# A change to a kernel

A Trainium2 kernel in raw Bass. Each change is traced through the code before it is run; then its result is given, and at the end why.

## The inputs

From the reference program:

~~~python
D_MODEL = 1024
BATCH = 1
SEQ = 128
DEPTH = 2
DEC_BATCH = 1
DEC_SEQ = 256
PAST_LEN = 128
GRID_W = 64
N_MIXERS = 2
N_CONV_LAYERS = (DEPTH + 1) // 2
N_MLA_LAYERS = DEPTH // 2
N_MOD = 6
CONV_WIDTH = 31
CONV_PAD = CONV_WIDTH // 2
N_HEADS = 16
QK_NOPE_DIM = 128
ROPE_DIM = 64
QK_HEAD_DIM = QK_NOPE_DIM + ROPE_DIM
V_HEAD_DIM = 128
Q_LORA_RANK = 512
KV_LORA_RANK = 256
AXIS_ROPE_DIM = ROPE_DIM // 2
ROPE_BASE = 10000.0
Q_BLOCK = 128
D_FF = 2816
N_EXPERTS = 8
TOP_K = 2
D_FF_EXPERT = 1536
EPS = 1e-6
F32 = jnp.float32
kernel_name = 'hybrid_conv_mla_diffusion_step'
_drawn_inputs = setup_inputs
def setup_inputs(seed: int = 0) -> dict:
    key = jax.random.key(seed)
    ks = iter(jax.random.split(key, 48))
    D = D_MODEL
    NC = N_CONV_LAYERS
    NM = N_MLA_LAYERS
    def w(shape, fan_in, mult=1.0):
        return jax.random.normal(next(ks), shape, F32) * (mult * fan_in ** -0.5)
    def gain(shape):
        return 1.0 + 0.1 * jax.random.normal(next(ks), shape, F32)
    def bias(shape):
        return 0.02 * jax.random.normal(next(ks), shape, F32)
    def nrm(shape):
        return jax.random.normal(next(ks), shape, F32)
    return {
        'x_prompt': nrm((BATCH, SEQ, D)),
        'x_sample': nrm((DEC_BATCH, DEC_SEQ, D)),
        'c': nrm((DEC_BATCH, D)),
        'cache_ckv': nrm((DEC_BATCH, NM, PAST_LEN, KV_LORA_RANK)),
        'cache_krope': nrm((DEC_BATCH, NM, PAST_LEN, ROPE_DIM)),
        'c_ctx': nrm((D,)),
        'ada_w': w((DEPTH, D, N_MOD * D), D, 0.5),
        'ada_b': bias((DEPTH, N_MOD * D)),
        'norm1_g': gain((DEPTH, D)),
        'norm2_g': gain((DEPTH, D)),
        'conv_pw1': w((NC, D, 2 * D), D),
        'conv_dw': w((NC, CONV_WIDTH, D), CONV_WIDTH),
        'conv_dw_b': bias((NC, D)),
        'conv_ln_g': gain((NC, D)),
        'conv_ln_b': bias((NC, D)),
        'conv_pw2': w((NC, D, D), D),
        'ffn_w1': w((NC, D, D_FF), D),
        'ffn_w3': w((NC, D, D_FF), D),
        'ffn_w2': w((NC, D_FF, D), D_FF),
        'mla_wdq': w((NM, D, Q_LORA_RANK), D),
        'mla_q_norm_g': gain((NM, Q_LORA_RANK)),
        'mla_wuq': w((NM, Q_LORA_RANK, N_HEADS * QK_HEAD_DIM), Q_LORA_RANK),
        'mla_wdkv': w((NM, D, KV_LORA_RANK + ROPE_DIM), D),
        'mla_kv_norm_g': gain((NM, KV_LORA_RANK)),
        'mla_wukv': w((NM, KV_LORA_RANK, N_HEADS * (QK_NOPE_DIM + V_HEAD_DIM)), KV_LORA_RANK),
        'mla_q_qk_g': gain((NM, QK_HEAD_DIM)),
        'mla_k_qk_g': gain((NM, QK_HEAD_DIM)),
        'mla_wo': w((NM, N_HEADS * V_HEAD_DIM, D), N_HEADS * V_HEAD_DIM),
        'moe_router': w((NM, D, N_EXPERTS), D),
        'moe_w1': w((NM, N_EXPERTS, D, D_FF_EXPERT), D),
        'moe_w3': w((NM, N_EXPERTS, D, D_FF_EXPERT), D),
        'moe_w2': w((NM, N_EXPERTS, D_FF_EXPERT, D), D_FF_EXPERT),
    }
def setup_inputs(seed=0):
    import zlib
    import numpy as np
    out = dict(_drawn_inputs(seed))
    spreads = {}
    factors = {'cache_ckv': 3.126,
     'cache_krope': 4.005,
     'conv_dw_b': 3.602,
     'conv_ln_b': 5.497,
     'mla_q_norm_g': 5.183,
     'mla_q_qk_g': 4.236,
     'mla_k_qk_g': 7.446}
    for name, (base, spread) in spreads.items():
        noise = np.random.default_rng([zlib.crc32(name.encode()), seed]).standard_normal(out[name].shape)
        drawn = base * np.exp(spread * noise) if base else spread * noise
        out[name] = __import__('jax').numpy.asarray(drawn.astype(out[name].dtype))
    for name, factor in factors.items():
        out[name] = (out[name] * factor).astype(out[name].dtype)
    return out
~~~

## The kernel

This version passes the check below. Parts that the changes do not touch are left out, as marked.

~~~python
import numpy as np
from contextlib import ExitStack
import concourse.bass as bass
from concourse import mybir
# ... lines 5 to 10 stand in the diff
ds = bass.ds
P = 128
# ... lines 13 to 15 left out
TOP_K = 2
# ... lines 17 to 24 left out
class Steps:
    def __init__(self, eng, sem):
        self.eng, self.sem, self.n, self.loop = eng, sem, 0, None
    def __call__(self, ins):
        ins.then_inc(self.sem, 1)
        self.n += 1
        self.eng.wait_ge(self.sem, at(self.n, self.loop))
    def begin(self, reg, per):
        self.loop, self.first, self.per = (reg, per), self.n, per
    def end(self, turns):
        assert self.n - self.first == self.per, (self.n - self.first, self.per)
        self.loop, self.n = None, self.first + self.per * turns
def hybrid_conv_mla_diffusion_step(nc, d, out):
    DEPTH, D, _ = d["ada_w"].shape
    DK = D // P
    NP_TOK = d["x_prompt"].shape[1]
    NS_TOK = d["x_sample"].shape[1]
    T = NP_TOK + NS_TOK
    TC = T // P
    PAST = d["cache_ckv"].shape[2]
    CW = d["conv_dw"].shape[1]
# ... lines 46 to 56 left out
    NE = d["moe_router"].shape[2]
# ... lines 58 to 60 left out
    NX = (TOP_K * T - 1) // P
# ... lines 62 to 72 left out
    GRP = MLA + 4
    NPAIR = NH // 2
    MOE = GRP + 3 * NPAIR
# ... lines 76 to 85 left out
    with ctx:
        def sb(name, shape, dt=F32):
            return ctx.enter_context(nc.sbuf_tensor(name, shape, dt))
        def share(name, *groups):
            made, most = [], 0
            for group in groups:
                with ExitStack() as s:
                    made.append([s.enter_context(nc.sbuf_tensor(n, shape, dt)) for n, shape, dt in group])
                most = max(most, sum(-(-int(np.prod(shape[1:])) * 4 // 64) * 16 for _, shape, _ in group))
            sb(name, [P, most])
            return made
# ... lines 97 to 100 left out
        ident = sb("ident", [P, P])
        ones = sb("ones", [P, P])
        vT = sb("vT", [P, 64])
        modv = sb("modv", [P, DEPTH, 2, 4, DK])
        modA = sb("modA", [P, DEPTH, 2, 2, DK])
        st = sb("st", [P, 64])
        nr = sb("nr", [P, 3, 16])
        nri = sb("nri", [P, 2, 16], I32)
# ... lines 109 to 115 stand in the diff
             ("cqTh", [P, 4, T], F32R), ("ckTl", [P, 2, KC * P], F32R), ("cqTl", [P, 4, T], F32R)],
# ... lines 117 to 123 stand in the diff
            [("v", [P, DK, CV], F32)],
            [("k_sb", [P, KC, 2, P], F32), ("v_sb", [P, 2, KC, 2, P], F32)])
        (hf,), (diag,), (yacc,), (cqf, ckv) = share(
# ... lines 127 to 151 left out
        ps = ctx.enter_context(nc.psum_tensor("ps", [P, 8, 512], F32))
# ... lines 153 to 164 left out
        def sem(name):
            if name not in named:
                named[name] = ctx.enter_context(nc.semaphore(name))
            return named[name]
# ... lines 169 to 185 left out
        def load(sp, s, src, view, loop=None):
# ... lines 187 to 202 left out
        def make_lo(eng, s, loop=None):
            eng.wait_ge(hi_made, at(split_no(s) + 1, loop))
            free_parts(eng, s, loop)
            eng.tensor_tensor(wl[:, split_no(s) % HL, :], raw[:, s % RAW, :], wh[:, split_no(s) % HL, :],
                              ALU.subtract).then_inc(lo_made, 1)
# ... lines 208 to 217 left out
        def rsqrt(step, dst, src, n, shape=None):
# ... lines 219 to 276 left out
        def norm_dve_rows(dve, step, q, y, ready):
            def inverse(c):
                dve.wait_ge(sem("rooted"), ROOTED.index(q) * TC + c + 1)
                dve.reciprocal(st[:, 4 + c:5 + c], st[:, 20 + c:21 + c]).then_inc(sem("rstd"), 1)
# ... lines 281 to 292 left out
        def norm_pe_rows(pe, q, banks):
# ... lines 294 to 298 left out
            for j in range(4):
                pe.transpose(ps[:, banks[j], 2 * P:3 * P], xn[:, 2, j * P:(j + 1) * P], ident[:, :]).then_inc(sem("turned"), 1)
# ... lines 301 to 325 left out
        def split_block(dve, q, made, per, j):
# ... lines 327 to 329 left out
            dve.tensor_tensor(hTl[:, j, :], hf[:, j, :], hTh[:, j, :], ALU.subtract).then_inc(sem(q + "_h_lo"), 1)
# ... lines 331 to 336 left out
        def _(sp):
            def load_ada(s, layer, n):
# ... lines 339 to 344 stand in the diff
                for i in range(2):
# ... lines 346 to 354 left out
            w1, w3 = (d[n][0].rearrange("(k p) n -> p k n", p=P) for n in ("ffn_w1", "ffn_w3"))
            w2 = d["ffn_w2"][0].rearrange("(k p) n -> p k n", p=P)
# ... lines 357 to 413 left out
            sp.wait_ge(sem("tab_ready"), 1)
# ... lines 415 to 427 left out
        def _(pool):
            pool.memset(ident[:, :], 0.0).then_inc(sem("consts"), 1)
            pool.memset(ones[:, :], 1.0).then_inc(sem("consts"), 1)
            pool.memset(epsc[:, :], EPS).then_inc(sem("consts"), 1)
            pool.wait_ge(sem("consts"), 1)
            pool.affine_select(out=ident[:, :], in_=ident[:, :], compare_op=ALU.not_equal, fill=1.0, base=0,
                               pattern=[[-1, P]], channel_multiplier=1).then_inc(sem("consts"), 1)
# ... lines 435 to 467 left out
            for t in range(NT):
                for table in (xs_dram, ys_dram):
                    pool.dma_start(table[t * P:(t + 1) * P, :], blank).then_inc(sem("tables_blank"), 16)
# ... lines 471 to 506 left out
            pool.memset(yacc[:, :, :], 0.0).then_inc(sem("yacc_zero"), 1)
# ... lines 508 to 513 stand in the diff
            for cond in (1, 0):
                for i in range(2):
                    pool.dma_start(gains[:, cond, i, :], mod_rows[1, cond, i].partition_broadcast(P)).then_inc(sem("gains_in"), 16)
            pool.wait_ge(sem("att_y"), TC * NPAIR + 1)
            pool.memset(before[:, :], 1.0).then_inc(sem("moe_const"), 1)
            pool.iota(iota[:, :], pattern=[[1, P]], base=0, channel_multiplier=0,
                      allow_small_or_imprecise_dtypes=True).then_inc(sem("moe_const"), 1)
# ... lines 521 to 527 stand in the diff
                               pattern=[[1, P]], channel_multiplier=-1).then_inc(sem("moe_const"), 1)
            pool.memset(gate_s[:, 0:512], 0.0).then_inc(sem("moe_const"), 1)
# ... lines 530 to 532 left out
            pool.wait_ge(sem("tok_made"), TC)
            for i in range(TOP_K):
# ... lines 535 to 540 stand in the diff
                for i, dst in enumerate((yacc, xn)):
                    pool.indirect_dma_start(out=dst[:, c, :], out_offset=None, in_=ys_dram[:, :],
# ... lines 543 to 548 left out
        def _(act):
# ... lines 550 to 557 left out
            vrow(QKG, d["mla_q_qk_g"][0:1, 0:P])
            vrow(KKG, d["mla_k_qk_g"][0:1, 0:P])
# ... lines 560 to 567 stand in the diff
                    act.wait_ge(sem("diag_used"), n - DIAGS + 1)
                act.activation(diag[:, n % DIAGS, :], ident[:, :], ACT.Copy,
                               scale=dwT[:, w * DK + j:w * DK + j + 1]).then_inc(sem("diag_made"), 1)
# ... lines 571 to 573 left out
            norm_act(act, "conv", 0, 0, "x_in", 32, CONV_BANKS)
            act.wait_ge(sem("dw_made"), 2)
# ... lines 576 to 587 left out
            for i in range(PE_BLOCKS):
# ... lines 589 to 593 left out
                act.wait_ge(sem("diag_used"), CW * (i + 1))
                act.activation(v[:, DVE_BLOCKS + i, :], ps[:, i, 0:CV], ACT.Identity,
                               bias=vT[:, DWB + DVE_BLOCKS + i:DWB + DVE_BLOCKS + i + 1]).then_inc(sem("conv_evac"), 1)
# ... lines 597 to 603 left out
            for j in range(DK):
                act.wait_ge(sem("ln_scaled"), j + 1)
                for a, b, o in ((0, P, 0), (P, T, SV - P)):
                    act.activation(hf[:, j, a:b], v[:, j, a + o:b + o], ACT.Silu, scale=vT[:, LNG + j:LNG + j + 1],
                                   bias=vT[:, LNB + j:LNB + j + 1]).then_inc(sem("ln_done"), 1)
# ... lines 609 to 678 left out
            for k in range(4):
                act.wait_ge(sem("cq_turned"), k + 1)
                act.activation(cqf[:, k, :], ps[:, k, 0:T], ACT.Copy,
                               scale=vT[:, QNG + k:QNG + k + 1]).then_inc(sem("cq_scaled"), 1)
# ... lines 683 to 697 left out
            def turned_k(n, L):
                act.wait_ge(sem("k_turned"), at(n + 1, L(1)))
                act.activation(KT[:, :, :], ps[:, 6:8, :], ACT.Copy, scale=vT[:, KKG:KKG + 1]).then_inc(sem("kT_made"), 1)
# ... lines 701 to 705 left out
            def turned_q(n, L):
                act.wait_ge(sem("q_turned"), at(n + 1, L(1)))
                act.activation(QB[:, 0:2, :], ps[:, 6:8, 0:T], ACT.Copy,
                               scale=vT[:, QKG:QKG + 1]).then_inc(sem("qT_made"), 1)
            def attend(n, i, g=None, more=True):
                L = turns(g)
                for part, tokens in enumerate(((0, 1), (2,))):
                    act.wait_ge(sem("max_made"), at(2 * n + part + 1, L(2)))
# ... lines 714 to 746 left out
            act.activation(QB[:, 0:2, :], ps[:, 4:6, 0:T], ACT.Copy, scale=vT[:, QKG:QKG + 1]).then_inc(sem("qT_made"), 1)
# ... lines 748 to 756 left out
            def token_root(c):
# ... lines 758 to 775 stand in the diff
            make_hi(act, MOE + 2)
            act.wait_ge(sem("gap_made"), 1)
            act.activation(rt[:, 9, :, 1:2], rt[:, 9, :, 0:1], ACT.Exp).then_inc(sem("token_steps"), 1)
# ... lines 779 to 789 left out
            for i in range(2):
                act.wait_ge(sem("gathered"), i + 1)
                act.activation(hgh[:, 4 * i:4 * i + 4, :].rearrange("p a b -> p (a b)"), ps[:, 2 + i, :],
                               ACT.Copy).then_inc(sem("token_steps"), 1)
            for k in range(2 * UP - 1):
                make_hi(act, MOE + k + 3)
                if k == UP + 1:
                    act.wait_ge(sem("last_tile"), TC + 1)
                    for c in range(TC):
                        act.activation(sel[:, c, :], ident[:, :], ACT.Copy, scale=rt[:, 9, c, 3:4])
                    act.activation(selT[:, :], ps[:, 6, 0:T], ACT.Copy).then_inc(sem("last_tile"), 1)
# ... lines 801 to 827 left out
            act.wait_ge(sem("tab_ready"), 1)
# ... lines 829 to 839 left out
            act.activation(yh[:, :], ps[:, 6:8, :].rearrange("p a b -> p (a b)"), ACT.Copy,
                           scale=slot_w[:, 0:1]).then_inc(sem("last_tile"), 1)
        @block.vector
# ... lines 843 to 852 stand in the diff
                if q >= 2:
# ... lines 854 to 872 left out
            def add_taps(first, end):
                for m in range(first, end):
# ... lines 875 to 879 left out
                    else:
                        dve.wait_ge(taps, m - 1)
                        dve.scalar_tensor_tensor(out=v[:, j, :], in0=u[:, j, w:w + CV], scalar=dwT[:, w * DK + j:w * DK + j + 1],
                                                 in1=v[:, j, :], op0=ALU.mult, op1=ALU.add).then_inc(taps, 1)
            def glu(t):
                dve.wait_ge(sem("sig_made"), t + 1)
                b = 2 - 2 * (t % 2)
                for a, e, o in ((0, P, PAD), (P, T, 2 * PAD)):
# ... lines 888 to 893 stand in the diff
            split_block(dve, "conv", "conv_modulated", 2, 0)
            make_lo(dve, PW1)
# ... lines 896 to 898 left out
            dve.wait_ge(sem("dw_made"), 2)
# ... lines 900 to 923 left out
            dve.wait_ge(sem("dve_taps"), DVE_BLOCKS * CW)
# ... lines 925 to 951 left out
            def hidden(b, value, loop, up, free):
# ... lines 953 to 960 left out
                dve.tensor_tensor(fl[:, b, :], ff[:, b, :], fh[:, b, :], ALU.subtract).then_inc(sem("ffn_lo"), 1)
# ... lines 962 to 1025 left out
            for k in range(2):
                dve.wait_ge(sem("ck_hi"), k + 1)
                dve.tensor_tensor(ckTl[:, k, :], ps[:, 3 + k, :], ckTh[:, k, :], ALU.subtract).then_inc(sem("ck_lo"), 1)
# ... lines 1029 to 1038 left out
            for k in range(4):
# ... lines 1040 to 1042 left out
                dve.tensor_tensor(cqTl[:, k, :], cqf[:, k, :], cqTh[:, k, :], ALU.subtract).then_inc(sem("cq_lo"), 1)
            dve.wait_ge(sem("kr_ready"), 1)
            def keys(n, L):
# ... lines 1046 to 1056 left out
                dve.tensor_tensor(krh[:, :, :, :], kr_rot[:, :, :].unsqueeze(2).to_broadcast([P, KC, 2, RD]),
                                  rk.unsqueeze(3).to_broadcast([P, KC, 2, RD]), ALU.mult).then_inc(sem("k_scaled"), 1)
            def query_sums(n, L):
                dve.wait_ge(sem("q_square"), at(n + 1, L(1)))
                dve.tensor_reduce(st[:, 32:38], QB[:, :, :].rearrange("p a b -> p (a b)")
                                  .rearrange("p (c r) -> p c r", r=QKD), AX, ALU.add).then_inc(sem("q_summed"), 1)
# ... lines 1063 to 1071 left out
            def attend(n, g=None, more=True):
                L = turns(g)
                out_chunk = kv_chunk(n + 1) + 2
                def add_out(c):
                    if c < 2:
                        dve.wait_ge(sem("out_made"), at(2 * n + c + 1, L(2)))
                    else:
                        dve.wait_ge(chunk_used, at((out_chunk if more else MOE - 1) + 1, L(3)))
# ... lines 1080 to 1084 left out
                for part, tokens in enumerate(((0, 1), (2,))):
                    c0, c1 = tokens[0], tokens[-1] + 1
                    dve.wait_ge(sem("scored"), at(2 * n + part + 1, L(2)))
# ... lines 1088 to 1092 left out
                    dve.wait_ge(sem("max_raw"), at(6 * n + 4 + 2 * part, L(6)))
# ... lines 1094 to 1096 left out
                for part, tokens in enumerate(((0, 1), (2,))):
                    c0, c1 = tokens[0], tokens[-1] + 1
                    dve.wait_ge(sem("exp_made"), at(6 * n + 4 + 2 * part, L(6)))
# ... lines 1100 to 1112 left out
                if more:
                    make_lo(dve, out_chunk, L(3))
                    keys(n + 1, L)
                else:
                    dve.wait_ge(sem("att_y"), TC * n + 1)
# ... lines 1118 to 1124 stand in the diff
                                          ALU.mult).then_inc(sem("router_made"), 1)
                for h in range(2):
                    dve.wait_ge(sem("p_turned"), at(2 * n + h + 1, L(2)))
                    dve.tensor_copy(pT[:, h, 512:7 * P], ps[:, 5 + 2 * h, 0:T]).then_inc(sem("pT_lo"), 1)
                    if not more:
                        step(dve.tensor_tensor(routerB[:, h, :, :], router[:, :, :],
                                               modv[:, 1, h, 2, :].unsqueeze(2).to_broadcast([P, DK, NE]), ALU.mult))
# ... lines 1132 to 1141 left out
                for h in range(2):
                    dve.wait_ge(sem("oT_hi"), at(2 * n + h + 1, L(2)))
                    dve.tensor_tensor(oTl[:, h, :], ps[:, 3 + h, 0:T], oTh[:, h, :], ALU.subtract).then_inc(sem("oT_lo"), 1)
# ... lines 1145 to 1152 left out
                else:
# ... lines 1154 to 1156 left out
                    for c in range(TC):
                        if c < 2:
                            dve.wait_ge(sem("out_made"), 2 * n + c + 1)
                        else:
                            dve.wait_ge(chunk_used, MOE)
# ... lines 1162 to 1165 left out
                        if c == 1:
                            dve.wait_ge(sem("token_steps"), 2)
                            dve.reciprocal(st[:, 9:10], st[:, 6:7]).then_inc(sem("token_rstd"), 1)
# ... lines 1169 to 1175 left out
            dve.tensor_reduce(st[:, 32:38], pr[:, :, :].rearrange("p a b -> p (a b)")[:, 0:2 * TC * QKD]
                              .rearrange("p (c r) -> p c r", r=QKD), AX, ALU.add).then_inc(sem("q_summed"), 1)
# ... lines 1178 to 1186 left out
                step.end(NPAIR // 2 - 1)
            attend(NPAIR - 2)
# ... lines 1189 to 1223 stand in the diff
            dve.wait_ge(sem("token_rstd"), TC)
            for c in range(TC):
                step(dve.scalar_tensor_tensor(out=L[:, c, :], in0=logits[:, c, :], scalar=st[:, 9 + c:10 + c],
                                              in1=shifted[:, 1 if c == 0 else 0, :], op0=ALU.mult, op1=ALU.add))
# ... lines 1228 to 1234 stand in the diff
            step(dve.scalar_tensor_tensor(out=L2, in0=O1, scalar=GONE, in1=L, op0=ALU.mult, op1=ALU.add))
# ... lines 1236 to 1257 stand in the diff
            step(dve.tensor_scalar(ex, cnt, float(P), None, ALU.is_gt))
            for b in range(2, TC):
                step(dve.scalar_tensor_tensor(out=ex, in0=cnt, scalar=float(b * P), in1=ex, op0=ALU.is_gt, op1=ALU.add))
            step(dve.tensor_tensor(upto[:, :, :], upto[:, :, :], ex.unsqueeze(1).to_broadcast([P, NE, NE]), ALU.mult))
            step(dve.tensor_reduce(cum, upto[:, :, :], AX, ALU.add))
            step(dve.tensor_tensor(cux, cum, ex, ALU.subtract))
            step(dve.tensor_tensor(skip, cux, iota[:, 0:NE], ALU.subtract))
            step(dve.tensor_scalar(skip, skip, float(NE - 1), float(P), ALU.add, ALU.mult))
            step(dve.scalar_tensor_tensor(out=W, in0=rk, scalar=float(P), in1=skip.unsqueeze(1).to_broadcast(wide),
                                          op0=ALU.is_ge, op1=ALU.mult))
            step(dve.tensor_tensor(W, W, rk, ALU.add))
            step(dve.scalar_tensor_tensor(out=W, in0=iota[:, 0:NE].unsqueeze(1).to_broadcast(wide), scalar=float(P), in1=W,
                                          op0=ALU.mult, op1=ALU.add))
            for i, chosen in enumerate((O1, O2)):
# ... lines 1272 to 1307 stand in the diff
                                  hi.rearrange("p a b -> p (a b)"), ALU.subtract).then_inc(sem("xg_lo"), 1)
# ... lines 1309 to 1316 left out
            def hidden_lo(g, loop):
                dve.wait_ge(sem("hg_hi"), at(g + 1, loop))
                dve.tensor_tensor(hgl[:, 4 * g:4 * g + 4, :].rearrange("p a b -> p (a b)"), ps[:, 3 + g, :],
                                  hgh[:, 4 * g:4 * g + 4, :].rearrange("p a b -> p (a b)"),
                                  ALU.subtract).then_inc(sem("hg_lo"), 1)
            for k in range(1, 2 * UP - 1):
# ... lines 1323 to 1328 stand in the diff
                    dve.wait_ge(sem("last_tile"), TC + 2)
# ... lines 1330 to 1332 left out
            product(MOE + 2 * UP, None, 1, groups=(1,))
# ... lines 1334 to 1353 left out
            def own_rows(c):
                dve.wait_ge(sem(f"y_back{c}"), 16 * TOP_K)
                dve.scalar_tensor_tensor(out=yacc[:, c, :], in0=xn[:, c, :], scalar=gap[:, c, 1:2], in1=yacc[:, c, :],
                                         op0=ALU.mult, op1=ALU.add).then_inc(sem("y_split"), 1)
            for g in range(NG):
                hidden_lo(g, (last, 3))
            for k in range(-1, 3):
                make_lo(dve, NEXT + k + 3, (last, TILE_CH))
# ... lines 1362 to 1371 stand in the diff
                step(dve.tensor_tensor(yacc[:, c, :], ps[:, 2 * c:2 * c + 2, :].rearrange("p a b -> p (a b)"),
# ... lines 1373 to 1375 left out
        def _(pe):
# ... lines 1377 to 1379 left out
            pe.transpose(ps[:, 7, 0:2 * DK], cnd[:, :], ident[0:2 * DK, 0:2 * DK]).then_inc(sem("cond_turned"), 1)
            pe.wait_ge(sem("cst_made"), 1)
            def turn_vectors():
# ... lines 1383 to 1386 left out
                pe.transpose(ps[:, 7, 2 * P:2 * P + n], vec[0:n, 2, :], ident[0:n, 0:n]).then_inc(sem("vec_turned"), 1)
# ... lines 1388 to 1394 left out
            def turn_rows(q):
                pe.wait_ge(sem("rows_added"), q + 1)
                for i in range(4):
                    last = pe.transpose(ps[:, ADA_BANKS[q][1], i * P:(i + 1) * P], ar[:, q % 2, i * P:(i + 1) * P], ident[:, :])
# ... lines 1399 to 1405 stand in the diff
                    norm_pe(pe, "conv", CONV_BANKS, range(6))
# ... lines 1407 to 1429 left out
            def mean_of(j, first=False, last=False):
                if j >= DVE_BLOCKS:
                    pe.wait_ge(sem("conv_evac"), j - DVE_BLOCKS + 1)
                else:
                    pe.wait_ge(sem("dve_taps"), (j // 2 + 1) * 2 * CW - 1 + j % 2)
                return pe.matmul(ps[:, 4, 0:CV], ones[:, :], v[:, j, :], start=first, stop=last)
            n_ada = 0
            for m in range(PE_BLOCKS * CW):
                i, w = m // CW, m % CW
                pe.wait_ge(sem("diag_made"), m + 1)
                pe.matmul(ps[:, i, 0:CV], diag[:, m % DIAGS, :], u[:, DVE_BLOCKS + i, w:w + CV],
                          start=w == 0, stop=w == CW - 1).then_inc(sem("diag_used"), 1)
# ... lines 1442 to 1663 left out
            def attend(n, i, g=None, more=True):
# ... lines 1665 to 1672 left out
                for h in range(2):
# ... lines 1674 to 1678 left out
                    pe.transpose(ps[:, 5 + 2 * h, 2 * P:3 * P], pr[:, h, 0:P], ident[:, :]).then_inc(sem("p_turned"), 1)
# ... lines 1680 to 1739 left out
            for c in range(TC):
                pe.wait_ge(*((sem("x_kept"), 1) if c == 0 else (sem("router_made"), 4 + c)))
                for k in range(DK):
                    j = k % 4
                    last = pe.matmul(ps[32 * j:32 * j + 32, R_BANKS[c], 0:P], routerA[:, 1 if c == 0 else 0, k, :],
# ... lines 1745 to 1747 left out
            pe.matmul(ps[:, 5, TC * NE:(TC + 2) * NE], ones[:, :], shifted[:, :, :].rearrange("p c e -> p (c e)"), start=True, stop=True)
            for c in range(TC):
# ... lines 1750 to 1758 stand in the diff
            for b in range(TC - 1):
                last = pe.matmul(ps[:, 7, (b + 1) * NE:TC * NE], ones[:, :],
                                 M[:, b:b + 1, :].to_broadcast([P, TC - 1 - b, NE]) if b < TC - 2 else M[:, b, :],
                                 start=False, stop=b == TC - 2)
            last.then_inc(sem("ranked"), 1)
            pe.wait_ge(sem("sel_made"), TC)
            for c in range(TC):
                pe.wait_ge(sem("tok_made"), c + 1)
                for k in range(DK):
                    last = pe.matmul(ps[:, 2 + k // 4, k % 4 * P:k % 4 * P + P], xn[:, c, k * P:(k + 1) * P], sel[:, c, :],
# ... lines 1769 to 1777 stand in the diff
                for n in range(4):
# ... lines 1779 to 1801 left out
            for i in range(UP):
                if i in (0, 2):
                    pe.wait_ge(sem("first_lo"), 1 + i // 2)
                up_chunk(MOE, i, 0, hgh, hgl, None)
            for i in range(UP):
                up_chunk(MOE + UP, i, 3, hgh, hgl, None)
                if i == 1:
                    pe.wait_ge(sem("last_tile"), TC)
# ... lines 1810 to 1813 left out
                    last.then_inc(sem("last_tile"), 1)
# ... lines 1815 to 1834 left out
            pe.wait_ge(sem("tab_ready"), 1)
# ... lines 1836 to 1843 left out
            for i in range(2 * NG):
                if i % 2 == 0:
                    pe.wait_ge(sem("hg_lo"), at(i // 2 + 1, (last_e, 3)))
# ... lines 1847 to 1862 stand in the diff
    rd = inputs["cache_krope"].shape[-1]
# ... lines 1864 to 1869 left out
    tab = np.zeros((2, keys, rd), np.float32)
    tab[0] = 1.0
# ... lines 1872 to 1876 left out
def kernel(**inputs):
# ... lines 1878 to 1883 left out
    (b, seq, dm), (db, dseq, _) = inputs["x_prompt"].shape, inputs["x_sample"].shape
    _, nm, _, rank = inputs["cache_ckv"].shape
# ... lines 1886 to 1890 left out
~~~

## The check

Each version is built for the chip and then run in the instruction-level simulator with its race detector on. The run must end, and the outputs must be finite and agree with the reference within bounds. A version can fail by a data race, a semaphore race, a deadlock, NaN or inf, wrong values, a read of memory that it has not written, or a refusal by the build. The simulator fills memory that was never written with NaN and refuses most reads of bytes that still belong to an earlier tile. The race detector takes semaphore waits and drains, with what follows from them, as order. Queue order serves between TensorE's matmuls and transposes, except in the row-tile case below; on another engine it does not order a compute instruction's write after an earlier compute instruction's read, whatever the distance. It also counts as data races, when nothing orders them, two engines on one PSUM bank and 32-partition quadrant, reads included; two matmuls from different row tiles of one tiling mode into one bank and quadrant; and two Pool instructions in which different Q7 cores both read or both write the same 16 partitions, the cores being counted from each operand's start partition. A wait on an engine's compute instruction covers its earlier compute instructions. Most reads of SBUF or PSUM bytes last written under another tensor's name are refused, padding included.

## Change 1, to the kernel above

~~~diff
--- before.py
+++ after.py
@@ -5,6 +5,7 @@
 F32 = mybir.dt.float32
 F32R = mybir.dt.float32r
 I32 = mybir.dt.int32
+BF16 = mybir.dt.bfloat16
 ALU = mybir.AluOpType
 ACT = mybir.ActivationFunctionType
 AX = mybir.AxisListType.X
@@ -109,7 +110,7 @@
         epsc = sb("epsc", [P, 1])
         gate = sb("gate", [P, 2, D])
         ((hTh, hTl), (ckTh, kr_rot, tq, cqTh, ckTl, cqTl), (xgh, xgl, hgh, hgl, yl),
-         (_, router, routerA, routerB, shifted, fold)) = share(
+         (_, router, routerA, routerB, shifted, fold, rev)) = share(
             "shared24",
             [("hTh", [P, DK, T], F32R), ("hTl", [P, DK, T], F32R)],
             [("ckTh", [P, 2, KC * P], F32R), ("kr_rot", [P, KC, RD], F32), ("tq", [P, 2, 2 * TC, RD], F32),
@@ -117,7 +118,7 @@
             [("xgh", [P, DK, P], F32R), ("xgl", [P, DK, P], F32R),
              ("hgh", [P, FE // P, P], F32R), ("hgl", [P, FE // P, P], F32R), ("yl", [P, D], F32R)],
             [("rows_pad", [P, 28, P], F32), ("router", [P, DK, NE], F32), ("routerA", [P, 2, DK, 32], F32),
-             ("routerB", [P, 2, DK, NE], F32), ("shifted", [P, 2, NE], F32), ("fold", [P, NE], F32)])
+             ("routerB", [P, 2, DK, NE], F32), ("shifted", [P, 2, NE], F32), ("fold", [P, NE], F32), ("rev", [P, TC, NE], F32)])
         (xn,), (v,), (k_sb, v_sb) = share(
             "shared12a",
             [("xn", [P, TC, D], F32)],
@@ -339,6 +340,9 @@
                 g, k = n // DK, n % DK
                 load(sp, s, d["ada_w"][layer, k * P:(k + 1) * P, g * CH:(g + 1) * CH], lambda slot: slot)
             for n in range(ADA_G):
+                if n == 3:
+                    sp.dma_start(x[:, 0, :], d["x_prompt"][0]).then_inc(sem("x_in"), 16)
+                    sp.dma_start(x[:, 1:3, :], d["x_sample"][0].rearrange("(c p) n -> p c n", p=P)).then_inc(sem("x_in"), 16)
                 load_ada(n, 0, n)
             for r in range(DK):
                 load(sp, PW1 + 3 * r, rows(d["conv_pw1"][0], 0, DK, r % 2 * D + r // 2 * 256, 256), as_rows(256, DK))
@@ -508,6 +512,8 @@
             fetch_gate(1, 0)
             pool.wait_ge(chunk_used, MOE - 2)
             pool.memset(routerA[:, :, :, :], 0.0).then_inc(sem("moe_const"), 1)
+            pool.iota(rev[:, :, :], pattern=[[0, TC], [-1, NE]], base=NE, channel_multiplier=0,
+                      allow_small_or_imprecise_dtypes=True).then_inc(sem("moe_const"), 1)
             pool.dma_start(router[:, :, :], d["moe_router"][0].rearrange("(k p) e -> p k e", p=P)).then_inc(sem("router_in"), 16)
             pool.wait_ge(sem("mod_kept"), 128)
             pool.wait_ge(sem("scored"), 2 * NPAIR)
@@ -521,7 +527,7 @@
             pool.iota(js[:, :, :], pattern=[[1, NX], [0, NE]], base=0, channel_multiplier=0,
                       allow_small_or_imprecise_dtypes=True).then_inc(sem("moe_const"), 1)
             pool.memset(upto[:, :, :], 1.0).then_inc(sem("moe_const"), 1)
-            pool.wait_ge(sem("moe_const"), 5)
+            pool.wait_ge(sem("moe_const"), 6)
             pool.affine_select(out=upto[:, :, :], in_=upto[:, :, :], compare_op=ALU.is_ge, fill=0.0, base=0,
                                pattern=[[1, NE], [-1, NE]], channel_multiplier=0).then_inc(sem("moe_const"), 1)
             pool.affine_select(out=before[:, :], in_=before[:, :], compare_op=ALU.is_gt, fill=0.0, base=0,
@@ -535,6 +541,23 @@
                 for c in range(TC):
                     pool.indirect_dma_start(out=xs_dram[:, :], out_offset=bass.IndirectOffsetOnAxis(ap=rows_of[:, c, i:i + 1], axis=0),
                                             in_=xn[:, c, :], in_offset=None).then_inc(sem("dispatched"), 16)
+            first = jt[:, 6, 0:1]
+            w1, w2 = rt[:, 9, :, 3:4], rt[:, 9, :, 4:5]
+            pool_step = Steps(pool, sem("moe_const"))
+            pool_step.n = 9
+            pool.wait_ge(sem("weights_made"), 1)
+            pool_step(pool.tensor_scalar(first, jt[:, 2, NE - 1:NE], float(NE - 1), float(P), ALU.add, ALU.mult))
+            pool_step(pool.tensor_scalar(off[:, :, :], rowf[:, :, :], first, None, ALU.subtract))
+            pool_step(pool.tensor_tensor(w2, rt[:, 9, :, 1:2], w1, ALU.mult))
+            pool_step(pool.tensor_scalar(GL[:, :, 0:2], off[:, :, 0:2], 0.0, None, ALU.is_ge))
+            pool_step(pool.tensor_tensor(GL[:, :, 0:1], GL[:, :, 0:1], w1, ALU.mult))
+            pool_step(pool.tensor_tensor(GL[:, :, 1:2], GL[:, :, 1:2], w2, ALU.mult))
+            pool_step(pool.tensor_tensor(GL[:, :, 0:1], GL[:, :, 0:1], GL[:, :, 1:2], ALU.add))
+            pool_step(pool.memset(GL[:, :, 1:2], 0.0))
+            for c in range(TC):
+                pool_step(pool.tensor_scalar(selL[:, c, :], iota[:, :], off[:, c, 0:1], None, ALU.is_equal))
+                pool_step(pool.tensor_scalar(before[:, :], iota[:, :], off[:, c, 1:2], None, ALU.is_equal))
+                pool.tensor_tensor(selL[:, c, :], selL[:, c, :], before[:, :], ALU.add).then_inc(sem("last_tile"), 1)
             pool.wait_ge(sem("dispatched"), 16 * TC * TOP_K)
             pool.wait_ge(sem("y_last"), 16)
             for c in range(TC):
@@ -560,8 +583,6 @@
             taps = d["conv_dw"][0].rearrange("w (k p) -> (w k) p", p=P)
             act.dma_start(vec[:, 1, :], taps[0:P, :]).then_inc(sem("vec_in"), 16)
             act.dma_start(vec[0:CW * DK - P, 2, :], taps[P:CW * DK, :]).then_inc(sem("vec_in"), 16)
-            act.dma_start(x[:, 0, :], d["x_prompt"][0]).then_inc(sem("x_in"), 16)
-            act.dma_start(x[:, 1:3, :], d["x_sample"][0].rearrange("(c p) n -> p c n", p=P)).then_inc(sem("x_in"), 16)
             def diagonal(n):
                 j, w = DVE_BLOCKS + n // CW, n % CW
                 if n >= DIAGS:
@@ -758,18 +779,18 @@
                 act.wait_ge(sem("mla_x"), c + 1)
                 act.activation(xn[:, c, :], x[:, c, :], ACT.Square, scale=D ** -0.5,
                                accum_out=st[:, c:c + 1]).then_inc(sem("token_steps"), 1)
-                act.wait_ge(sem("token_steps"), (1, 3, 6)[c])
+                act.wait_ge(sem("token_steps"), (1, 4, 6)[c])
                 act.activation(st[:, 6 + c:7 + c], st[:, c:c + 1], ACT.Sqrt, bias=epsc[:, 0:1]).then_inc(sem("token_steps"), 1)
             def token_scale(c):
                 act.wait_ge(sem("token_rstd"), c + 1)
                 act.activation(xn[:, c, :].rearrange("p (k q) -> p k q", k=DK), x[:, c, :].rearrange("p (q k) -> p k q", k=DK),
                                ACT.Copy, scale=st[:, 9 + c:10 + c]).then_inc(sem("token_steps"), 1)
             token_root(0)
-            token_root(1)
+            token_scale(0)
             act.wait_ge(sem("x_turned"), 1)
             act.activation(yacc[:, 0, :], ps[:, X_BANKS[0]:X_BANKS[0] + 2, :].rearrange("p a b -> p (a b)"),
                            ACT.Copy).then_inc(sem("x_kept"), 1)
-            token_scale(0)
+            token_root(1)
             token_root(2)
             token_scale(1)
             token_scale(2)
@@ -843,10 +864,6 @@
         def _(dve):
             step = Steps(dve, sem("dve_steps"))
             dve.wait_ge(sem("consts"), 4)
-            dve.wait_ge(sem("vec_turned"), 1)
-            dve.tensor_copy(dwT[:, 0:P], ps[:, 7, P:2 * P]).then_inc(sem("dw_made"), 1)
-            dve.tensor_copy(dwT[:, P:CW * DK], ps[:, 7, 2 * P:P + CW * DK]).then_inc(sem("dw_made"), 1)
-            dve.tensor_copy(vT[:, :], ps[:, 7, 0:64]).then_inc(sem("dw_made"), 1)
             def add_bias(q):
                 dve.wait_ge(ada_used, ADA_G * (q + 1))
                 dve.wait_ge(sem(f"bias_in{q // 3}"), 64)
@@ -888,6 +905,10 @@
                     dve.tensor_tensor(u[:, 2 * t:2 * t + 2, a + o:e + o], ps[:, b:b + 2, a:e], sig[:, :, a:e],
                                       ALU.mult).then_inc(sem("glu_done"), 1)
             norm_dve(dve, step, "conv")
+            dve.wait_ge(sem("vec_turned"), 1)
+            dve.tensor_copy(dwT[:, 0:P], ps[:, 7, P:2 * P]).then_inc(sem("dw_made"), 1)
+            dve.tensor_copy(dwT[:, P:CW * DK], ps[:, 7, 2 * P:P + CW * DK]).then_inc(sem("dw_made"), 1)
+            dve.tensor_copy(vT[:, :], ps[:, 7, 0:64]).then_inc(sem("dw_made"), 1)
             dve.wait_ge(sem("dw_made"), 3)
             add_bias(0)
             modulation(0)
@@ -1118,7 +1139,7 @@
                     dve.wait_ge(sem("gate_in"), 96)
                     earlier(0, 0)
                     dve.wait_ge(sem("router_in"), 16)
-                    dve.wait_ge(sem("moe_const"), 1)
+                    dve.wait_ge(sem("moe_const"), 2)
                     for cond in range(2):
                         dve.tensor_tensor(routerA[:, cond, :, 0:NE], router[:, :, :],
                                           modA[:, 1, 1, cond, :].unsqueeze(2).to_broadcast([P, DK, NE]),
@@ -1189,35 +1210,29 @@
             attend(NPAIR - 1, more=False)
             dve.wait_ge(sem("mla_x"), TC)
             for c in (1, 2):
-                dve.wait_ge(sem("token_steps"), (2, 4, 7)[c])
-                if c == 1:
-                    dve.reciprocal(st[:, 10:11], st[:, 7:8]).then_inc(sem("token_rstd"), 1)
                 dve.wait_ge(sem("x_turned"), c + 1)
                 dve.tensor_copy(yacc[:, c, :], ps[:, X_BANKS[c]:X_BANKS[c] + 2, :].rearrange("p a b -> p (a b)")).then_inc(sem("router_made"), 1)
-            dve.reciprocal(st[:, 11:12], st[:, 8:9]).then_inc(sem("token_rstd"), 1)
             dve.wait_ge(sem("gains_in"), 64)
             def modulate(c, part):
                 if part == 0:
-                    dve.wait_ge(sem("token_steps"), (5, 8, 9)[c])
+                    dve.wait_ge(sem("token_steps"), (3, 8, 9)[c])
                     step(dve.tensor_tensor(xn[:, c, :], xn[:, c, :], gains[:, 1 if c == 0 else 0, 0, :], ALU.mult))
                 else:
                     dve.tensor_tensor(xn[:, c, :], xn[:, c, :], gains[:, 1 if c == 0 else 0, 1, :],
                                       ALU.add).then_inc(sem("tok_made"), 1)
-            modulate(0, 0)
-            dve.wait_ge(sem("moe_const"), 7)
             for c in range(TC):
                 dve.wait_ge(sem("router_out"), c + 1)
                 dve.tensor_copy(folded[:, c, :], ps[:, R_BANKS[c], 0:P]).then_inc(sem("router_made"), 1)
-            modulate(0, 1)
+            modulate(0, 0)
+            for c in (1, 2):
+                dve.wait_ge(sem("token_steps"), (2, 5, 7)[c])
+                dve.reciprocal(st[:, 9 + c:10 + c], st[:, 6 + c:7 + c]).then_inc(sem("token_rstd"), 1)
             L, W, O1, O2, L2, GT, M, TMP = (rt[:, i, :, :] for i in range(8))
             stt = rt[:, 8, :, :]
             gap = rt[:, 9, :, :]
-            rev = rt[:, 10, :, :]
             wide = [P, TC, NE]
             def one(t, i):
                 return t[:, :, i:i + 1].to_broadcast(wide)
-            for c in range(TC):
-                step(dve.tensor_scalar(rev[:, c, :], iota[:, 0:NE], -1.0, float(NE), ALU.mult, ALU.add))
             dve.wait_ge(sem("logits_made"), 1)
             logits = ps[:, 5, 0:(TC + 2) * NE].rearrange("p (c e) -> p c e", e=NE)
             step(dve.tensor_copy(shifted[:, :, :], logits[:, TC:TC + 2, :]))
@@ -1228,7 +1243,7 @@
             def best(src, oh, m):
                 step(dve.tensor_reduce(stt[:, :, m:m + 1], src, AX, ALU.max))
                 step(dve.tensor_tensor(W, src, one(stt, m), ALU.is_equal))
-                step(dve.tensor_tensor(W, W, rev, ALU.mult))
+                step(dve.tensor_tensor(W, W, rev[:, :, :], ALU.mult))
                 step(dve.tensor_reduce(stt[:, :, m + 1:m + 2], W, AX, ALU.max))
                 step(dve.tensor_tensor(oh, W, one(stt, m + 1), ALU.is_equal))
             best(L, O1, 0)
@@ -1236,22 +1251,17 @@
             best(L2, O2, 2)
             step(dve.tensor_tensor(M, O1, O2, ALU.add))
             dve.tensor_tensor(gap[:, :, 0:1], stt[:, :, 2:3], stt[:, :, 0:1], ALU.subtract).then_inc(sem("gap_made"), 1)
-            modulate(1, 0)
+            modulate(0, 1)
+            dve.wait_ge(sem("moe_const"), 9)
             dve.wait_ge(sem("ranked"), 1)
             rk = ps[:, 7, 0:TC * NE].rearrange("p (c e) -> p c e", c=TC)
             step(dve.scalar_tensor_tensor(out=R[:, :, :], in0=rk[:, :, 0:1], scalar=BIG, in1=M[:, :, 0:1], op0=ALU.add, op1=ALU.mult))
             step(dve.tensor_scalar(R[:, :, :], R[:, :, :], -BIG, None, ALU.add))
             for c in range(TC):
                 dve.tensor_scalar(sel[:, c, :], iota[:, :], R[:, c, :], None, ALU.is_equal).then_inc(sem("sel_made"), 1)
-            modulate(1, 1)
-            modulate(2, 0)
-            modulate(2, 1)
-            make_lo(dve, MOE + 1)
-            for i in range(2):
-                dve.wait_ge(sem("token_steps"), 3 * TC + 2 + i)
-                dve.tensor_tensor(hgl[:, 4 * i:4 * i + 4, :].rearrange("p a b -> p (a b)"), ps[:, 2 + i, :],
-                                  hgh[:, 4 * i:4 * i + 4, :].rearrange("p a b -> p (a b)"), ALU.subtract).then_inc(sem("first_lo"), 1)
-            make_lo(dve, MOE + 2)
+            for c in (1, 2):
+                for part in range(2):
+                    modulate(c, part)
             cnt, ex, cum, cux, skip = (jt[:, i, :] for i in (0, 1, 2, 3, 5))
             dve.wait_ge(sem("ranked"), 2)
             step(dve.tensor_copy(cnt, ps[:, 6, TC * NE:TC * NE + NE]))
@@ -1272,36 +1282,31 @@
                 step(dve.tensor_tensor(TMP, W, chosen, ALU.mult))
                 step(dve.tensor_reduce(rowf[:, :, i:i + 1], TMP, AX, ALU.add))
             dve.tensor_copy(rows_of[:, :, :], rowf[:, :, :]).then_inc(sem("rows_made"), 1)
-            dve.wait_ge(sem("token_steps"), 3 * TC + 1)
-            step(dve.tensor_scalar(gap[:, :, 2:3], gap[:, :, 1:2], 1.0, None, ALU.add))
-            step(dve.reciprocal(gap[:, :, 3:4], gap[:, :, 2:3]))
+            for i in range(2):
+                dve.wait_ge(sem("token_steps"), 3 * TC + 2 + i)
+                dve.tensor_tensor(hgl[:, 4 * i:4 * i + 4, :].rearrange("p a b -> p (a b)"), ps[:, 2 + i, :],
+                                  hgh[:, 4 * i:4 * i + 4, :].rearrange("p a b -> p (a b)"), ALU.subtract).then_inc(sem("first_lo"), 1)
+            make_lo(dve, MOE + 1)
+            make_lo(dve, MOE + 2)
+            def weights():
+                dve.wait_ge(sem("token_steps"), 3 * TC + 1)
+                step(dve.tensor_scalar(gap[:, :, 2:3], gap[:, :, 1:2], 1.0, None, ALU.add))
+                dve.reciprocal(gap[:, :, 3:4], gap[:, :, 2:3]).then_inc(sem("weights_made"), 1)
             has, to, w = xj[:, 0, :, :], xj[:, 1, :, :], xj[:, 2, :, :]
             over = [P, NX, NE]
-            step(dve.tensor_tensor(w, cum.unsqueeze(1).to_broadcast(over), js[:, :, :], ALU.is_gt))
-            step(dve.tensor_tensor(to, cux.unsqueeze(1).to_broadcast(over), js[:, :, :], ALU.is_le))
-            step(dve.tensor_tensor(has, to, w, ALU.mult))
             ids = jt[:, 4, :]
-            step(dve.tensor_copy(ids[:, 0:1], cum[:, NE - 1:NE]))
-            step(dve.memset(ids[:, 1:2], float(NE - 1)))
-            step(dve.tensor_tensor(w, has, iota[:, 0:NE].unsqueeze(1).to_broadcast(over), ALU.mult))
-            step(dve.tensor_reduce(ids[:, 2:NX + 2], w, AX, ALU.add))
-            dve.tensor_copy(tab[0:1, 0:NX + 2], ids[0:1, 0:NX + 2]).then_inc(sem("tab_ready"), 1)
+            def extra_tiles():
+                step(dve.tensor_tensor(w, cum.unsqueeze(1).to_broadcast(over), js[:, :, :], ALU.is_gt))
+                step(dve.tensor_tensor(to, cux.unsqueeze(1).to_broadcast(over), js[:, :, :], ALU.is_le))
+                step(dve.tensor_tensor(has, to, w, ALU.mult))
+            def table():
+                step(dve.tensor_copy(ids[:, 0:1], cum[:, NE - 1:NE]))
+                step(dve.memset(ids[:, 1:2], float(NE - 1)))
+                step(dve.tensor_tensor(w, has, iota[:, 0:NE].unsqueeze(1).to_broadcast(over), ALU.mult))
+                step(dve.tensor_reduce(ids[:, 2:NX + 2], w, AX, ALU.add))
+                dve.tensor_copy(tab[0:1, 0:NX + 2], ids[0:1, 0:NX + 2]).then_inc(sem("tab_ready"), 1)
             make_lo(dve, MOE + 3)
-            first = jt[:, 6, 0:1]
-            step(dve.tensor_scalar(first, cum[:, NE - 1:NE], float(NE - 1), float(P), ALU.add, ALU.mult))
-            step(dve.tensor_scalar(off[:, :, :], rowf[:, :, :], first, None, ALU.subtract))
-            step(dve.scalar_tensor_tensor(out=GL[:, :, 0:1], in0=off[:, :, 0:1], scalar=0.0, in1=gap[:, :, 3:4],
-                                          op0=ALU.is_ge, op1=ALU.mult))
-            step(dve.tensor_tensor(gap[:, :, 4:5], gap[:, :, 1:2], gap[:, :, 3:4], ALU.mult))
-            step(dve.scalar_tensor_tensor(out=GL[:, :, 1:2], in0=off[:, :, 1:2], scalar=0.0, in1=gap[:, :, 4:5],
-                                          op0=ALU.is_ge, op1=ALU.mult))
-            step(dve.tensor_tensor(GL[:, :, 0:1], GL[:, :, 0:1], GL[:, :, 1:2], ALU.add))
-            step(dve.memset(GL[:, :, 1:2], 0.0))
-            step(dve.memset(GL[:, 0:1, 1:2], 1.0))
-            for c in range(TC):
-                step(dve.tensor_scalar(selL[:, c, :], iota[:, :], off[:, c, 0:1], None, ALU.is_equal))
-                dve.scalar_tensor_tensor(out=selL[:, c, :], in0=iota[:, :], scalar=off[:, c, 1:2], in1=selL[:, c, :],
-                                         op0=ALU.is_equal, op1=ALU.add).then_inc(sem("last_tile"), 1)
+            weights()
             def rows_lo(dst, hi, b, value):
                 dve.wait_ge(*value)
                 dve.tensor_tensor(dst.rearrange("p a b -> p (a b)"), ps[:, b:b + 2, :].rearrange("p a b -> p (a b)"),
@@ -1323,6 +1328,10 @@
                 if k == 2 * UP - 2:
                     product(MOE + 2 * UP, None, 1, groups=(0,))
                 make_lo(dve, MOE + k + 3)
+                if k == 2:
+                    extra_tiles()
+                if k == 4:
+                    table()
                 if k == UP + 1:
                     dve.wait_ge(sem("last_tile"), TC + 1)
                     step(dve.tensor_copy(slot_w[:, :], ps[:, 7, 0:2]))
@@ -1362,10 +1371,10 @@
                 if k == 1:
                     own_rows(0)
             own_rows(1)
-            own_rows(2)
             dve.wait_ge(sem("last_tile"), TC + 3)
             dve.scalar_tensor_tensor(out=yl[:, :], in0=ps[:, 6:8, :].rearrange("p a b -> p (a b)"), scalar=slot_w[:, 0:1],
                                      in1=yh[:, :], op0=ALU.mult, op1=ALU.subtract).then_inc(sem("y_split"), 1)
+            own_rows(2)
             for c in range(TC):
                 dve.wait_ge(sem("scattered"), c + 1)
                 dve.wait_ge(sem("gate_in"), 128)
@@ -1399,7 +1408,7 @@
                 last.then_inc(sem("rows_turned"), 1)
             for n in range(ADA_G):
                 ada(n, 0, n)
-                if n == 2:
+                if n == 5:
                     turn_vectors()
                 if n == 6:
                     pe.wait_ge(sem("dw_made"), 3)
@@ -1750,9 +1759,9 @@
                 pe.wait_ge(sem("router_made"), 7 + c)
                 last = pe.matmul(ps[:, 5, c * NE:(c + 1) * NE], folded[:, c, :], fold[:, :], start=True, stop=True)
             last.then_inc(sem("logits_made"), 1)
-            pe.wait_ge(sem("moe_const"), 8)
+            pe.wait_ge(sem("moe_const"), 9)
             for i in range(2):
-                pe.matmul(ps[:, 2 + i, :], ident[:, :], gate_s[:, 0:512], start=True, stop=False)
+                pe.matmul(ps[:, 2 + i, :], gate_s[:, 0:P // 2].bitcast(BF16), gate_s[:, 0:256].bitcast(BF16), start=True, stop=False)
             pe.wait_ge(sem("gap_made"), 1)
             M = rt[:, 6, :, :]
             pe.matmul(ps[:, 7, 0:TC * NE], before[:, :], M.rearrange("p c e -> p (c e)"), start=True, stop=False)
@@ -1769,9 +1778,10 @@
                                      start=False, stop=c == TC - 1 and k % 4 == 3)
                     if c == TC - 1 and k % 4 == 3:
                         last.then_inc(sem("gathered"), 1)
-            for b in range(TC):
-                last = pe.matmul(ps[:, 6, TC * NE:(TC + 1) * NE], ones[:, :], M[:, b, :], start=b == 0, stop=b == TC - 1)
-            last.then_inc(sem("ranked"), 1)
+                if c == 0:
+                    for b in range(TC):
+                        last = pe.matmul(ps[:, 6, TC * NE:(TC + 1) * NE], ones[:, :], M[:, b, :], start=b == 0, stop=b == TC - 1)
+                    last.then_inc(sem("ranked"), 1)
             def up_chunk(s, i, b, xh, xl, loop):
                 wait_parts(pe, s + i, loop)
                 hi, lo = parts(s + i, 512, 4)
@@ -1847,16 +1857,25 @@
                 down_chunk(NEXT, i, (last_e, TILE_CH))
             pe.wait_ge(sem("xg_lo"), at(1, (last_e, 1)))
             pe.wait_ge(sem("last_tile"), TC + 2)
-            for c in range(TC):
-                pe.wait_ge(sem("y_split"), c + 1)
+            def own(c):
                 for h in range(2):
                     pe.matmul(ps[:, 2 * c + h, :], sel[:, c, :], yacc[:, c, h * 512:(h + 1) * 512], start=True, stop=False)
-                pe.wait_ge(sem("y_split"), TC + 1)
+            def scatter(c):
                 for h in range(2):
                     pe.matmul(ps[:, 2 * c + h, :], selT[:, c * P:(c + 1) * P], yh[:, h * 512:(h + 1) * 512], start=False, stop=False)
                     last = pe.matmul(ps[:, 2 * c + h, :], selT[:, c * P:(c + 1) * P], yl[:, h * 512:(h + 1) * 512],
                                      start=False, stop=True)
                 last.then_inc(sem("scattered"), 1)
+            pe.wait_ge(sem("y_split"), 1)
+            own(0)
+            pe.wait_ge(sem("y_split"), 2)
+            own(1)
+            pe.wait_ge(sem("y_split"), 3)
+            scatter(0)
+            scatter(1)
+            pe.wait_ge(sem("y_split"), 4)
+            own(2)
+            scatter(2)
 _OUTS = ["y_prompt", "y_sample", "new_ckv", "new_krope"]
 def shape_tables(inputs):
     n = inputs["x_sample"].shape[1]
~~~

### Trace

1. Hunks in order.
 - BF16 is named.
 - `rev` [P,TC,NE] is appended to the fourth "shared24" group.
 - The two `x_in` DMAs move from ACT to SP at n==3.
 - Pool: an iota into `rev`, and the moe_const wait goes 5 to 6.
 - Pool: a new block writes jt[:,6], off, gap column 4, GL, selL and `before`, and increments `last_tile`.
 - ACT: token_scale(0) precedes token_root(1), with new token_steps numbers.
 - DVE: the dw copies move after norm_dve. The moe_const waits become 2 and 9.
 - DVE: reciprocals, modulate, hgl, weights, extra_tiles and table are reordered. own_rows(2) moves after yl.
 - PE: turn_vectors at n==5, moe_const 9, bf16 zero matmuls into banks 2 and 3, the second `ranked` matmul (bank 6) after c==0, and a reordered own/scatter tail.

2. Placement of `rev`. Its group has rows_pad 14336 bytes, router 256, routerA 2048, routerB 512, shifted 64 and fold 32 (64 padded), so `rev` lies near 17.3 KB. The group with hTh and hTl is 24576 bytes, so the maximum does not grow. The bytes belonged to ckTl (14336 to 18432 with KC=4). routerA, at 14592 to 16640, touches both halves of ckTl and is memset just before, after `pool.wait_ge(chunk_used, MOE - 2)`. The same wait covers `rev`. The later tenant hgl (14336 to 20480) is written by DVE after `best`, whose reads of `rev` go through `step`. Its values are NE-e, as before. DVE waits moe_const 2, and `rev` is increment 2. Closed.

3. moe_const counts: routerA 1, rev 2, before 3, iota 4, js 5, upto 6. The wait for 6 precedes the affine_selects, 7 and 8, and gate_s is 9. PE and DVE wait for 9. `pool_step.n = 9` makes the first step wait for 10. Lines 530-532 are left out, but the printed increments agree with the old constants 5, 7 and 8. Every increment is Pool's. Did DVE's removed wait for 7 guard something read before the new one? It guarded iota for the old rev loop. The next printed reader of iota is `sel`, after the wait for 9. js and upto follow later. Closed.

4. The start of the kernel. SP issues the x loads after three ada loads. At most ada(0..2) must free slots, and those use no x. PE turns the vectors at n==5, then at n==6 waits dw_made 3. DVE reaches the dw copies only after norm_dve("conv"), which needs ACT's statistics and hence `x_in` 32. ACT runs norm_act before its `act.wait_ge(sem("dw_made"), 2)`. The remaining question is whether norm_dve waits on norm_pe, which stands behind dw_made at n==6. Its body is left out. In the printed relative norm_dve_rows, the helper `inverse` starts with `rooted`, which ACT raises, and `reciprocal`. No printed cycle exists.

5. token_steps. root(0) gives 1 and 2, scale(0) 3, root(1) 4 and 5, root(2) 6 and 7, scale(1) 8, scale(2) 9, Exp 10, the hgh copies 11 and 12. The tables (1,4,6), (2,5,7) and (3,8,9) match. scale(0) needs token_rstd 1, which DVE makes inside attend at c==1 after token_steps 2. That precedes DVE's x_turned waits, so ACT goes on to x_kept and PE to the first router matmul. DVE then copies folded, waits 3, and makes reciprocals after 5 and 7. `token_rstd` reaches 3 before the logits use it. No cycle.

6. xn: root(0)'s square is waited at 1 before scale(0) overwrites xn[:,0,:]. modulate(0,0) waits 3 and modulate(0,1) follows a step. router_made keeps its order: x_turned copies 5 and 6, folded 7 to 9, as PE's `4 + c` and `7 + c` require. Closed.

7. PE's zero matmul: 64 fp32 columns give 128 bf16 weights and 256 give 512 moving columns, output [128,512] fp32, one bank. All bits are zero from the memset of 0:512, covered by moe_const 9. The later fp32 matmuls accumulate on the same full quadrants. Legal by sizes.

8. `ranked` 2 now follows c==0. Does DVE's bank 6 read meet a PE write? PE then writes banks 2 and 3 for c=1 and 2. DVE issues modulate(1) and (2) before waiting ranked 2, and PE's c==0 needs only tok_made 1 and sel_made 3. The next printed use of banks 6 and 7 is the last_tile work, gated by last_tile TC, which Pool raises after weights_made and so after DVE's reads of cnt and rk. Closed.

9. The hgl move: DVE waits 11 and 12, which need `gathered`, which needs tok_made 3, already issued. up_chunk waits first_lo. make_lo keeps the order MOE+1, +2, +3. No cycle.

10. Pool's block: weights_made follows DVE's steps for cum and rowf, and Exp. Concurrent DVE work writes xj and jt[:,4] and reads jt[:,2]. Pool writes jt[:,6] and only reads jt[:,2], so nothing overlaps. All operands are SBUF; GPSIMD has no PSUM port by the Trainium skill's GPSIMD page, and none is used. That page also warns that consecutive Pool instructions are no barrier between cores; each dependent step has a wait, and every operand starts at partition 0.

11. `before` is rewritten each trip. PE's read of it ended before ranked 1, which precedes weights_made. In trip c=1, does its write race with trip 0's unwaited tensor_tensor, which reads it? The waited step on selL[:,1,:] lies between, and a wait on an engine's compute instruction covers its earlier compute instructions. The same holds for c=2. last_tile gets three Pool increments, PE waits TC, and then PE and ACT raise it in chain as before.

12. GL: column 0 is (off0>=0)*w1 + (off1>=0)*w2, as before. The write of 1.0 into column 1 of chunk 0 is gone. It reaches only slot_w[:,1], and the printed users take `slot_w[:, 0:1]`. Lines 1330-1332 are left out; no printed reader is hurt.

13. The table: first_lo is waited at i 0 and 2, and UP=6, so k runs 1 to 10. SP's tab_ready wait sits after its static loads, in partly unseen lines; DVE needs up to MOE+7 before the table. PE's tab_ready wait follows the first expert's up chunks. No cycle is shown.

14. The tail: y_split is own(0) 1, own(1) 2, yl 3, own(2) 4; PE waits 1, 2, 3, 4. Banks 2c and 2c+1 are separate from yl's 6:8. hg_lo and xg_lo waits precede, clearing earlier DVE readers. `scattered` rises 1, 2, 3, so DVE reads banks 0 and 1 while PE is on others. own_rows(2) waits y_back2, which needs nothing from yl. Closed.

15. Weighing. No fault was followed to a failure. The riskiest new access is Pool's reuse of `before`, closed by `pool_step(pool.tensor_scalar(selL[:, c, :], ...))`. The residual risk is the unseen body of norm_dve and the unseen SP lines (deadlock), then slot_w column 1. The forecast is a pass.

Verdict before the run: it passes the check (chance of passing: 80 in 100).

### Result

The version passed the check. It also gave the right result on a Trainium2 chip.

## Why change 1 passed

A near version failed with a data race:

~~~text
RaceCondition: Single-core race (core 0)
READ(rev) without proper synchronization with prior op WRITE(rev) which is Pool instruction #87, but this READ is only synchronized with Pool instructions through #86.
Prior Instruction I-1018 :  PL Iota out=[dt.float32@rev_set:[[24, 128], [1, 24]]] pattern=[[0, 3], [-1, 8]] base=8 channel_multiplier=0  update:S[moe_const]++1
Current Instruction I-4056 : DVE TensorTensor wait:S[dve_steps]>=329 out=[dt.float32@rt_set+24:[[288, 128], [1, 24]]] in=[dt.float32@rt_set+24:[[288, 128], [1, 24]], dt.float32@rev_set:[[24, 128], [1, 24]]] op=AluOpType.mult  update:S[dve_steps]++1
  F
~~~

From that version to this one:

~~~diff
--- before.py
+++ after.py
@@ -1140,5 +1140,5 @@
                     earlier(0, 0)
                     dve.wait_ge(sem("router_in"), 16)
-                    dve.wait_ge(sem("moe_const"), 1)
+                    dve.wait_ge(sem("moe_const"), 2)
                     for cond in range(2):
                         dve.tensor_tensor(routerA[:, cond, :, 0:NE], router[:, :, :],
~~~

The easiest place to break is the new table `rev`, which Pool writes with an iota and DVE reads in `best` through `W, W, rev[:, :, :], ALU.mult`. The iota is Pool's second `moe_const` increment, after the `routerA` memset. DVE's wait before the router products is now `dve.wait_ge(sem("moe_const"), 2)`, so it covers both, and everything DVE issues later, `best` included, comes after the iota.

The near version kept 1 there. That value covers only the memset: the message says the read is "only synchronized with Pool instructions through #86", while the iota is Pool instruction #87. The reader named is the DVE TensorTensor mult on `rev_set`, the line in `best`. The wait for 9 does not help, because `dve.wait_ge(sem("moe_const"), 9)` stands after both calls of `best`; the old wait for 7, which came earlier on DVE, was removed by this change.

The rule comes from the check and the message: a read of what another engine wrote needs a semaphore wait that reaches its writer. The Trainium skill's overview says the same, that engines run in parallel and synchronize only through semaphores.

The other new cross-engine path, Pool's weights block, starts behind `pool.wait_ge(sem("weights_made"), 1)`, and each dependent step there waits.

The trace in hindsight. Step 2 decided it: "DVE waits moe_const 2, and `rev` is increment 2", which is the line the near version lacked. Step 3 asked what the removed wait for 7 had guarded and answered "It guarded iota for the old rev loop"; that holds for the old code, and step 2 supplies the new guard for `rev`. Recounted: `moe_const` 1 to 9, `token_steps` 1 to 12, `y_split` 1 to 4 all agree with the printed waits. 

Steps 4 and 13 rested on left-out lines, norm_dve's body and SP's later loads; step 12 on the unseen use of `slot_w`; step 3 partly on lines between the Pool increments. The pass settles the deadlock and value doubts for this version.

To carry over. When a table moves from one engine to another, find the first read on the consumer and check that a wait issued before it reaches the new writer's increment; a higher wait that stands after the read does not count, and a removed wait may have been the only earlier one.
